# A change to a kernel

A Trainium2 kernel in raw Bass. Each change is traced through the code before it is run; then its result is given, and at the end why.

## The inputs

From the reference program:

~~~python
D_MODEL = 2048
BATCH = 1
SEQ = 256
DEPTH = 2
N_MIXERS = 2
N_HEADS = 16
HEAD_DIM = D_MODEL // N_HEADS
DSA_KV_HEADS = 4
DSA_GROUP = N_HEADS // DSA_KV_HEADS
IDX_HEADS = 16
IDX_DIM = 128
TOPK_MAX = 256
Q_BLOCK = 128
D_FF = 5632
CONV_WIDTH = 3
ROPE_THETA = 10000.0
NORM_EPS = 1e-6
N_A_LAYERS = (DEPTH + 1) // 2
N_B_LAYERS = DEPTH // 2
DSA_Q_COLS = N_HEADS * HEAD_DIM
DSA_KV_COLS = DSA_KV_HEADS * HEAD_DIM
DSA_QI_COLS = IDX_HEADS * IDX_DIM
DSA_KI_COLS = IDX_DIM
DSA_WI_COLS = IDX_HEADS
DSA_IN_COLS = DSA_Q_COLS + 2 * DSA_KV_COLS + DSA_QI_COLS + DSA_KI_COLS + DSA_WI_COLS
kernel_name = "hybrid_stickbreaking_dsa_convffn"
_drawn_inputs = setup_inputs
def setup_inputs(seed: int = 0) -> dict:
    key = jax.random.key(seed)
    ks = jax.random.split(key, 16)
    f32 = jnp.float32
    def nrm(k, shape, fan_in):
        return jax.random.normal(k, shape, f32) * (fan_in ** -0.5)
    def gain(k, shape):
        return 1.0 + 0.02 * jax.random.normal(k, shape, f32)
    return {
        "x": jax.random.normal(ks[0], (BATCH, SEQ, D_MODEL), f32),
        "attn_norm_g": gain(ks[1], (DEPTH, D_MODEL)),
        "ffn_norm_g": gain(ks[2], (DEPTH, D_MODEL)),
        "sb_w_qkv": nrm(ks[3], (N_A_LAYERS, D_MODEL, 3 * N_HEADS * HEAD_DIM), D_MODEL),
        "sb_w_o": nrm(ks[4], (N_A_LAYERS, N_HEADS * HEAD_DIM, D_MODEL), N_HEADS * HEAD_DIM),
        "dsa_w_in": nrm(ks[5], (N_B_LAYERS, D_MODEL, DSA_IN_COLS), D_MODEL),
        "dsa_q_norm_g": gain(ks[6], (N_B_LAYERS, HEAD_DIM)),
        "dsa_k_norm_g": gain(ks[7], (N_B_LAYERS, HEAD_DIM)),
        "dsa_ik_norm_g": gain(ks[8], (N_B_LAYERS, IDX_DIM)),
        "dsa_w_o": nrm(ks[9], (N_B_LAYERS, N_HEADS * HEAD_DIM, D_MODEL), N_HEADS * HEAD_DIM),
        "ffn_w_up": nrm(ks[10], (DEPTH, D_MODEL, 2 * D_FF), D_MODEL),
        "ffn_conv_w": nrm(ks[11], (DEPTH, CONV_WIDTH, 2 * D_FF), CONV_WIDTH),
        "ffn_conv_b": 0.01 * jax.random.normal(ks[12], (DEPTH, 2 * D_FF), f32),
        "ffn_w_down": nrm(ks[13], (DEPTH, D_FF, D_MODEL), D_FF),
    }
def setup_inputs(seed=0):
    import zlib
    import numpy as np
    out = dict(_drawn_inputs(seed))
    spreads = {}
    factors = {'dsa_q_norm_g': 8.0, 'dsa_k_norm_g': 8.0, 'dsa_ik_norm_g': 3.512, 'ffn_conv_b': 3.808}
    for name, (base, spread) in spreads.items():
        noise = np.random.default_rng([zlib.crc32(name.encode()), seed]).standard_normal(out[name].shape)
        drawn = base * np.exp(spread * noise) if base else spread * noise
        out[name] = __import__('jax').numpy.asarray(drawn.astype(out[name].dtype))
    for name, factor in factors.items():
        out[name] = (out[name] * factor).astype(out[name].dtype)
    return out
~~~

## The kernel

This version passes the check below. Parts that the changes do not touch are left out, as marked.

~~~python
from contextlib import ExitStack
import numpy as np
import concourse.bass as bass
from concourse import mybir
F32 = mybir.dt.float32
F32R = mybir.dt.float32r
ALU = mybir.AluOpType
ACT = mybir.ActivationFunctionType
AX = mybir.AxisListType
P = 128
D = 2048
T = 256
KT = D // P
FF = 5632
FT = FF // P
NH = 16
# ... lines 17 to 22 left out
WI_SCALE = float(P) ** -0.5 * float(NH) ** -0.5
BIG = 1e30
PIECE = 1024
RING = 4
QKV0 = PAIRS * 12
WO = 4 * 8
UPG = FF // 512
UP = UPG * 16
DN = 4 * (FT // 2)
BASE_L1 = QKV0 + WO + UP + DN
L1_QI0 = BASE_L1
L1_KI = L1_QI0 + 4
L1_QI = L1_KI + 4
L1_V = L1_QI + 4 * (PAIRS - 1)
L1_K = L1_V + 8
# ... lines 38 to 51 stand in the diff
        def sem(name):
            return ctx.enter_context(nc.semaphore(name))
        psum = ctx.enter_context(nc.psum_tensor("psum", [P, 8, 512], F32))
# ... lines 55 to 71 stand in the diff
        idr = sb("idr", [P, P], F32R, att_ctx)
        with ExitStack() as l0:
# ... lines 74 to 81 left out
            v_hl = sb("v_hl", [P, 2, 2, T], F32R, l0)
# ... lines 83 to 90 left out
        v_all = sb("v_all", [P, 2, 512], F32, l1)
# ... lines 92 to 118 left out
        wi_s = sb("wi_s", [P, 2, NH], F32, l1)
# ... lines 120 to 132 stand in the diff
        up_sum = sem("up_sum")
        qb_copied, kb_copied, q_sum, k_sum = sem("qb_copied"), sem("kb_copied"), sem("q_sum"), sem("k_sum")
        q_scaled, k_scaled, q_hi, k_hi = sem("q_scaled"), sem("k_scaled"), sem("q_hi"), sem("k_hi")
        q_ready, k_ready, v_hi, v_ready = sem("q_ready"), sem("k_ready"), sem("v_hi"), sem("v_ready")
        sp_sum, sp_hi, aw_exp, aw_hi = sem("sp_sum"), sem("sp_hi"), sem("aw_exp"), sem("aw_hi")
        z_ready, az_ready, e_ready, l_ready, sp_ready = (sem(n) for n in ("z_ready", "az_ready", "e_ready", "l_ready", "sp_ready"))
        la_ready, a_ready, o_ready = sem("la_ready"), sem("a_ready"), sem("o_ready")
        att_hi, att_ready = sem("att_hi"), sem("att_ready")
        v1_ready, vcur_ready = sem("v1_ready"), sem("vcur_ready")
        tables_ready = sem("tables_ready")
        wi_copied, wi_sum, wi_turned, rcs_s, wis_ready = (sem(n) for n in ("wi_copied", "wi_sum", "wi_turned", "rcs_s", "wis_ready"))
        rb_copied, rb_sum, rb_u, rb_sq = sem("rb_copied"), sem("rb_sum"), sem("rb_u"), sem("rb_sq")
        ms_ready, ln_ready, rsn_ready = sem("ms_ready"), sem("ln_ready"), sem("rsn_ready")
        terms, roped, qr_ready = sem("terms"), sem("roped"), sem("qr_ready")
        lg_ready, rl_ready, sc_half, sc_ready = sem("lg_ready"), sem("rl_ready"), sem("sc_half"), sem("sc_ready")
        topk_s = sem("topk_step")
# ... lines 149 to 154 stand in the diff
        cos_t, sin_t = cst[:, C_COS:C_COS + T], cst[:, C_SIN:C_SIN + T]
        THREE = ((0, 0), (0, 1), (1, 0))
        at, width = (0, 128), (128, 256)
        def f32(ap):
# ... lines 159 to 164 stand in the diff
        @block.sync
        def _(sp_q):
            for n in range(RING):
                sp_q.dma_start(raw[:, n, :], wg[:, n, :]).then_inc(raw_full[n], 16)
            loops = (NPIECES - RING) // RING
            with sp_q.Fori(0, loops) as i:
                for s in range(RING):
                    sp_q.wait_ge(lo_ready, i * RING + s + 1)
                    sp_q.dma_start(raw[:, s, :], wg[:, bass.ds(i * RING + RING + s, 1), :]).then_inc(raw_full[s], 16)
            for n in range(RING * (loops + 1), NPIECES):
                sp_q.wait_ge(lo_ready, n - RING + 1)
                sp_q.dma_start(raw[:, n % RING, :], wg[:, n, :]).then_inc(raw_full[n % RING], 16)
# ... lines 177 to 186 stand in the diff
                if c >= NPIECES:
                    return
                act.wait_ge(raw_full[c % RING], times(i, 16 * per // RING) + 16 * (c // RING + 1))
# ... lines 190 to 215 stand in the diff
                        if head and g == 0:
                            head(e)
                        split(base + g * per + e + RING)
# ... lines 219 to 239 stand in the diff
                    act.wait_ge(a_ready, j)
# ... lines 241 to 244 left out
                act.copy(aw_hl[:, :, 0, :], aw[:, :, :]).then_inc(aw_hi, 1)
            def l0_out(j):
                act.wait_ge(o_ready, j + 1)
                act.copy(att[:, bass.ds(2 * j, 2), 0:T], psum[:, 7, :].rearrange("p (h t) -> p h t", h=2)).then_inc(att_hi, 1)
            def l0_pair(j, i, per, first):
                for e in range(12):
                    split((0 if i is not None else 12 * j) + e + RING, i, per)
# ... lines 252 to 259 stand in the diff
                    if e == 3:
                        act.wait_ge(piece_used, n0 + 4)
                        if not first:
                            act.wait_ge(q_ready, j)
                        act.copy(tq[:, :, :], psum[:, 0:2, T:2 * T]).then_inc(qb_copied, 1)
                    if e == 7:
                        act.wait_ge(piece_used, n0 + 8)
# ... lines 267 to 275 left out
                    if e == 9:
# ... lines 277 to 283 left out
                        act.activation(az[:, :, :], az[:, :, :], ACT.Ln, bias=1.0).then_inc(l_ready, 1)
                    if e == 11:
# ... lines 286 to 288 left out
                        act.copy(sp_hl[:, :, 0, :], sp[:, :, :]).then_inc(sp_hi, 1)
# ... lines 290 to 298 stand in the diff
            act.copy(tri_r[:, :], tri)
            act.copy(neg_r[:, :], neg_one)
            act.copy(sbm_r[:, :], cst[:, C_SBM:C_SBM + P]).then_inc(id_ready, 1)
# ... lines 302 to 304 left out
            def l0_tail(e):
# ... lines 306 to 312 left out
            def up_slot(layer, i, e, base):
                val = int(e >= 15)
# ... lines 315 to 319 left out
                if e in (8, 16):
                    act.wait_ge(up_scaled, u + 1)
                    for k in range(4):
                        last = act.activation(conv[:, k, :], upad[:, k, 0:T], ACT.Identity,
                                              scale=conv_scalars(layer, i, val, k, 0), bias=conv_scalars(layer, i, val, k, 3))
                    last.then_inc(tap0, 1)
                if e == 10:
                    act.wait_ge(tap2, u + 1)
                    act.activation(gates[:, :, :], conv[:, :, :], ACT.Silu).then_inc(silu_ready, 1)
                if e == 19:
                    act.wait_ge(gated, f + 1)
                    act.copy(hid[:, bass.ds(4 * i, 4), 0:T], gates[:, :, :]).then_inc(h_hi, 1)
            def mlp_layer(layer):
                base = BASE_WO[layer] + WO
                m = 1 + 2 * layer
# ... lines 335 to 343 stand in the diff
                with act.Fori(0, UPG) as i:
# ... lines 345 to 367 left out
            def exps(t):
                act.wait_ge(nm_ready, t + 1)
                for h in range(2):
                    for th in range(2):
                        c = slice(at[th], at[th] + width[th])
                        last = act.activation(pr[:, h, c], psum[:, 6 + h, c], ACT.Exp, bias=nmx[:, th, h:h + 1], scale=ATT_SCALE,
                                              accum_out=sums[:, th, h:h + 1])
                last.then_inc(p_ready, 1)
            def prt_copy(t):
                act.wait_ge(tr_ready, t + 1)
                act.copy(prt[:, :, :], psum[:, 6:8, 0:384]).then_inc(pt_ready, 1)
            def out_hi(t):
                act.wait_ge(av_ready, t + 1)
                act.copy(att[:, bass.ds(2 * t, 2), 0:T], psum[:, 4, :].rearrange("p (h t) -> p h t", h=2)).then_inc(att_hi, 1)
            def set_v(g):
                act.copy(v_cur[:, :, :], v_all[:, :, bass.ds(g * P, P)]).then_inc(vcur_ready, 1)
# ... lines 384 to 398 stand in the diff
            act.copy(wi_t[:, :], psum[:, 3, T:2 * T]).then_inc(wi_copied, 1)
            def block1(B, i, per, par, nb, prev_norm, t_relu, t_soft, t_av, base, v_g=None):
# ... lines 401 to 420 left out
            for e in range(8):
                if e % 4 == 0:
                    relu(6 + e // 4)
# ... lines 424 to 430 stand in the diff
            block1(11, None, 0, 0, 3, (2, 2), None, None, None, L1_Q)
# ... lines 432 to 441 left out
            def l1_tail(e):
# ... lines 443 to 454 left out
        def _(dve):
            def split(c, i=None, per=0):
                if c >= NPIECES:
# ... lines 458 to 482 stand in the diff
                        if head and g == 0:
                            head(e)
# ... lines 485 to 496 stand in the diff
                dve.tensor_tensor(dst[:, :, T:2 * T], psum[:, 7, :].rearrange("p (h t) -> p h t", h=2), f32(dst[:, :, 0:T]),
# ... lines 498 to 503 left out
            def l0_pair(j, i, per, first):
# ... lines 505 to 513 stand in the diff
                        l0_aw_lo(j - 1)
                    if e == 3 and not first:
# ... lines 516 to 527 left out
                    if e == 10:
                        dve.wait_ge(l_ready, j + 1)
                        dve.scalar_tensor_tensor(out=sp[:, :, :], in0=psum[:, 5:7, 0:384], scalar=0.0, in1=az[:, :, :],
                                                 op0=ALU.max, op1=ALU.add).then_inc(sp_sum, 1)
                    if e == 11:
                        dve.wait_ge(sp_hi, j + 1)
# ... lines 534 to 540 stand in the diff
            with dve.Fori(1, PAIRS) as i:
                l0_pair(i, i, 12, False)
            def l0_tail(e):
# ... lines 544 to 550 left out
            def up_slot(layer, i, e):
                val = int(e >= 15)
                u = 2 * UPG * layer + 2 * i + val
                f = UPG * layer + i
# ... lines 555 to 561 stand in the diff
                    for j, done in ((1, tap1), (2, tap2)):
# ... lines 563 to 570 left out
                if e == 20:
                    dve.wait_ge(h_hi, f + 1)
                    dst = hid[:, bass.ds(4 * i, 4), :]
                    dve.tensor_tensor(dst[:, :, T:2 * T], gates[:, :, :], f32(dst[:, :, 0:T]), ALU.subtract).then_inc(h_ready, 1)
            def mlp_layer(layer):
                base = BASE_WO[layer] + WO
                m = 1 + 2 * layer
                if layer == 0:
# ... lines 579 to 590 stand in the diff
                        up_slot(layer, i, e)
                out_groups(base + UP, FT // 2, 2 + 2 * layer, 7)
            mlp_layer(0)
            def evac(B, bank0, nh, nb):
                dve.wait_ge(rb_copied, B + 1)
                dve.tensor_tensor(tu[:, 0:nh, :], psum[:, bank0:bank0 + nh, 0:T], tu[:, 0:nh, :], ALU.add).then_inc(rb_sum, 1)
# ... lines 597 to 622 left out
            def rope_prev(B, kind, nb=None, parts=(0, 1)):
                if kind == "ki":
                    rope(B, 1, nb, rope_c[:, 2, :], rope_s[:, 2, :], ki[:, :].unsqueeze(1))
                elif kind == "qi":
                    first = isinstance(B, int) and B == 0
# ... lines 628 to 693 left out
            def index_weights():
# ... lines 695 to 708 stand in the diff
                        dve.tensor_scalar(rope_c[:, n, :], cos_t, vecs[:, V_DSA + n:V_DSA + n + 1], None, ALU.mult)
                        last = dve.tensor_scalar(rope_s[:, n, :], sin_t, vecs[:, V_DSA + n:V_DSA + n + 1], None, ALU.mult)
                    last.then_inc(tables_ready, 1)
                    dve.tensor_scalar(cmask2[:, :], cmask, -BIG, None, ALU.add).then_inc(tables_ready, 1)
# ... lines 713 to 716 left out
            evac(0, 0, 2, None)
# ... lines 718 to 728 stand in the diff
            def block1(B, i, per, par, nb, prev, t_score, t_soft, t_av, base, extra=None):
# ... lines 730 to 778 left out
            def l1_tail(e):
# ... lines 780 to 788 left out
        def _(pe):
            def mm(o, lhsT, rhs, start=False):
                return pe.matmul(o, lhsT, rhs, start=start, stop=True, skip_group_check=True)
            def proj(c, i, per, bank0, act_in, kts, k0_, cols, first):
                pe.wait_ge(lo_ready, times(i, per) + c + 1)
                s = c % RING
                for ct in range(cols // P):
                    for kk in range(kts):
                        w = slice(kk * cols + ct * P, kk * cols + (ct + 1) * P)
                        k = k0_ + kk
                        mm(psum[:, bank0 + ct, :], w_hi[:, s, w], act_in[:, k, :], first and kk == 0)
                        last = mm(psum[:, bank0 + ct, 0:T], w_lo[:, s, w], act_in[:, k, 0:T])
                last.then_inc(piece_used, 1)
            def proj_tokens(c, i, per, places, kts, k0_, cols, first):
                pe.wait_ge(lo_ready, times(i, per) + c + 1)
                s = c % RING
                for kk in range(kts):
                    w = slice(kk * cols, (kk + 1) * cols)
                    for th in range(2):
                        k = k0_ + kk
                        new = first and kk == 0 and places[th][1]
                        x_hi, x_lo = xg[:, k, th * P:(th + 1) * P], xg[:, k, T + th * P:T + (th + 1) * P]
                        mm(places[th][0], x_hi, w_hi[:, s, w], new)
# ... lines 812 to 838 stand in the diff
                if not (isinstance(j, int) and j == 0):
# ... lines 840 to 867 left out
            def l0_pair(j, i, per, first):
                c0 = 0 if i is not None else 12 * j
                for e in range(12):
                    kind, q = e // 4, e % 4
                    if first and kind == 0:
                        pe.wait_ge(xg_ready, q + 1)
                    if q == 0 and not first:
                        pe.wait_ge((q_ready, k_ready, v_ready)[kind], j)
                    if kind < 2:
                        proj(c0 + e, i, per, 2 * kind, xg, 4, 4 * q, 256, q == 0)
                    else:
# ... lines 879 to 885 stand in the diff
                    if e == 9:
                        if first:
# ... lines 888 to 892 left out
            def l0_tail(e):
# ... lines 894 to 897 left out
            def wo0_ready(e):
# ... lines 899 to 923 stand in the diff
                pe.wait_ge(rb_sq, nb + 1)
                if not (isinstance(nb, int) and nb == 0):
                    pe.wait_ge(rsn_ready, nb)
                mm(psum[:, 5, 0:nh * T], avg_h, usq[:, 0:nh, :], True).then_inc(ms_ready, 1)
# ... lines 928 to 966 left out
            def block1(B, i, per, par, prev_nh, prev_nb, t_log, t_score, g_score, t_tr, n_v, base):
# ... lines 968 to 973 left out
                for e in range(4):
# ... lines 975 to 981 left out
                    if e == 3:
                        if t_log is not None:
                            logits(t_log)
                        if t_tr is not None:
# ... lines 986 to 1000 stand in the diff
                block1(4 + 2 * i, i, 8, 0, 2, None, 2 * i + 2, None, None, None, None, L1_QI + 8)
# ... lines 1002 to 1014 left out
            def l1_tail(e):
# ... lines 1016 to 1024 left out
                    values(7, 4)
            def wo1_ready(e):
# ... lines 1027 to 1040 stand in the diff
    c[:, C_ID:C_ID + P] = np.eye(P)
    c[:, C_SBM:C_SBM + P] = np.where(s[:, None] >= s[None, :], -BIG, 0.0)
    causal = np.where(s[None, :] > s[:, None], -BIG, 0.0)
    c[:, C_CM:C_CM + P] = causal
    c[:, C_CM + 2 * P:C_CM + 3 * P] = causal
    inv = (1.0 / (np.float32(10000.0) ** (np.arange(0, P, 2, dtype=np.float32) / np.float32(P)))).astype(np.float32)
# ... lines 1047 to 1053 stand in the diff
    import concourse.bacc as bacc
    from concourse.bass_utils import run_bass_kernel_spmd
# ... lines 1056 to 1062 left out
    q, k, v, qi, kk, wi = np.split(win, np.cumsum([D, kv, kv, D, P]), axis=1)
    def mlp(layer):
        up = a["up"][layer]
        both = np.concatenate([_pieces(up[:, :FF], 2, 512), _pieces(up[:, FF:], 2, 512)], axis=1)
        return flat(both, _pieces(a["dn"][layer], 2, 512))
    qip = _pieces(qi, 4, 256)
    w_all = np.concatenate(
        flat(np.concatenate(qkv, axis=1), _pieces(a["wo0"][0], 2, 512)) + mlp(0)
# ... lines 1071 to 1076 left out
    taps = taps.reshape(2, 4, 2, UPG, 4, P).transpose(5, 0, 3, 2, 4, 1).reshape(P, -1)
    dsa = [a[n][0] for n in ("qg", "kg", "ig")]
# ... lines 1079 to 1084 stand in the diff
    }
# ... lines 1086 to 1093 stand in the diff
~~~

## The check

Each version is built for the chip and then run in the instruction-level simulator with its race detector on. The run must end, and the outputs must be finite and agree with the reference within bounds. A version can fail by a data race, a semaphore race, a deadlock, NaN or inf, wrong values, a read of memory that it has not written, or a refusal by the build. The simulator fills memory that was never written with NaN and refuses most reads of bytes that still belong to an earlier tile.

## Change 1, to the kernel above

~~~diff
--- before.py
+++ after.py
@@ -38,14 +38,15 @@
 L1_Q = L1_K + 8
 BASE_WO = (QKV0, L1_Q + 4 * PAIRS)
 NPIECES = BASE_WO[1] + WO + UP + DN
-GROUPS = 4 + 2 * UPG + 4
+OUT_BANK = (0, 2, 0, 6)
+TURN_BANK = 4
 V_GAIN = 0
 V_CONV = 4 * KT
 V_DSA = V_CONV + 2 * UPG * 32
 NV = V_DSA + 3
 C_TRI, C_ONE, C_AVG, C_ID, C_SBM, C_CM, C_COS, C_SIN = 0, 128, 256, 384, 512, 640, 1024, 1280
 NC = 1536
-def build(nc, x_in, w_all, vecs_in, consts_in, out):
+def build(nc, x_in, xtok_in, w_all, vecs_in, consts_in, out):
     with ExitStack() as ctx:
         def sb(name, shape, dt=F32, to=ctx):
             return to.enter_context(nc.sbuf_tensor(name, shape, dt))
@@ -55,17 +56,22 @@
         raw = sb("raw", [P, RING, PIECE])
         w_hi = sb("w_hi", [P, RING, PIECE], F32R)
         w_lo = sb("w_lo", [P, RING, PIECE], F32R)
-        xres = sb("xres", [P, KT, T])
+        xtok = sb("xtok", [P, 2, D])
         xg = sb("xg", [P, KT, 2 * T], F32R)
         vecs = sb("vecs", [P, NV + 1])
-        avg_d = sb("avg_d", [P, P])
-        rs = sb("rs", [P, T + 2])
+        idn = sb("idn", [P, 2, P])
+        rs = sb("rs", [P, T])
+        ss = sb("ss", [P, 2, 4])
+        ssum = sb("ssum", [P, 2])
+        rs_tok = sb("rs_tok", [P, 2])
         part = sb("part", [P, 4, T])
         upad = sb("upad", [P, 4, T + 2])
         conv = sb("conv", [P, 4, T])
         gates = sb("gates", [P, 4, T])
         with ExitStack() as mlp:
             hid = sb("hid", [P, FT, 2 * T], F32R, mlp)
+        with ExitStack() as head:
+            x_feat = sb("x_feat", [P, KT, T], F32, head)
         att_ctx = ctx.enter_context(ExitStack())
         att = sb("att", [P, NH, 2 * T], F32R, att_ctx)
         cst = sb("cst", [P, NC], F32, att_ctx)
@@ -120,13 +126,15 @@
         rcs = sb("rcs", [P, 2], F32, l1)
         raw_full = [sem(f"raw_full{s}") for s in range(RING)]
         hi_ready, lo_ready, piece_used = sem("hi_ready"), sem("lo_ready"), sem("piece_used")
-        gains_in, vecs_in_s, avg_in, cst_in = sem("gains_loaded"), sem("vecs_loaded"), sem("avg_loaded"), sem("cst_loaded")
+        gains_in, vecs_in_s, idn_in, cst_in = sem("gains_loaded"), sem("vecs_loaded"), sem("idn_loaded"), sem("cst_loaded")
         x_loaded = [sem(f"x_loaded{g}") for g in range(4)]
+        xtok_loaded = [sem(f"xtok_loaded{g}") for g in range(4)]
         stored, pads_zero, ones_set = sem("stored"), sem("pads_zero"), sem("ones_set")
-        acc_free, b_copied = sem("acc_free"), sem("b_copied")
+        acc_free, half_done, x_turned = sem("acc_free"), sem("half_done"), sem("x_turned")
         x_ready, sq_ready, sqsum_ready = sem("x_ready"), sem("sq_ready"), sem("sqsum_ready")
         xhi_ready, xg_ready = sem("xhi_ready"), sem("xg_ready")
         stat_ready, root_ready, rs_ready = sem("stat_ready"), sem("root_ready"), sem("rs_ready")
+        rt_ready, diag_ready = sem("rt_ready"), sem("diag_ready")
         rsq_ready, id_ready = sem("rsq_ready"), sem("id_ready")
         ub_copied, up_scaled, tap0, tap1, tap2 = sem("ub_copied"), sem("up_scaled"), sem("tap0"), sem("tap1"), sem("tap2")
         silu_ready, gated, h_hi, h_ready = sem("silu_ready"), sem("gated"), sem("h_hi"), sem("h_ready")
@@ -149,6 +157,8 @@
         s_ready, mx_ready, nm_ready, p_ready, rc_ready, pn_ready = (sem(n) for n in ("s_ready", "mx_ready", "nm_ready", "p_ready", "rc_ready", "pn_ready"))
         tr_ready, pt_ready, av_ready = sem("tr_ready"), sem("pt_ready"), sem("av_ready")
         wg = w_all.rearrange("n p k -> p n k")
+        eye, one = idn[:, 0, :], idn[:, 1, :]
+        diag = gates[:, 0, :]
         tri, neg_one = cst[:, C_TRI:C_TRI + P], cst[:, C_ONE:C_ONE + P]
         avg_h, ident = cst[:, C_AVG:C_AVG + P], cst[:, C_ID:C_ID + P]
         cmask = cst[:, C_CM:C_CM + 384]
@@ -159,6 +169,8 @@
             return ap.bitcast(F32)
         def gain(m, tile):
             return vecs[:, bass.ds(V_GAIN + m * KT + tile, 1)]
+        def turned(kk):
+            return psum[:, TURN_BANK + kk // 2, (kk % 2) * T:(kk % 2 + 1) * T]
         def times(i, n):
             return 0 if i is None else i * n
         block = ctx.enter_context(nc.Block())
@@ -177,10 +189,14 @@
         @block.gpsimd
         def _(pool):
             pool.memset(upad[:, :, 0:2], 0.0).then_inc(pads_zero, 1)
-            for g in range(4):
+            for g in range(3):
+                c = slice(512 * g, 512 * (g + 1))
                 pool.wait_ge(x_ready, 12 + g + 1)
-                pool.dma_start(out[:, 4 * g:4 * g + 4, :], xres[:, 4 * g:4 * g + 4, :]).then_inc(stored, 16)
-            pool.wait_ge(stored, 64)
+                pool.dma_start(out[:, :, c], xtok[:, :, c]).then_inc(stored, 16)
+            for th in range(2):
+                pool.wait_ge(x_ready, 16 + th)
+                pool.dma_start(out[:, th, 1536:], xtok[:, th, 1536:]).then_inc(stored, 16)
+            pool.wait_ge(stored, 80)
         @block.scalar
         def _(act):
             def split(c, i=None, per=0):
@@ -190,26 +206,29 @@
                 if c >= RING or i is not None:
                     act.wait_ge(piece_used, times(i, per) + c - RING + 1)
                 act.copy(w_hi[:, c % RING, :], raw[:, c % RING, :]).then_inc(hi_ready, 1)
-            def norm(m, g):
-                n = 4 * m + g
+            def norm_hi(m, g):
                 if m == 0:
                     split(g)
                     act.wait_ge(x_loaded[g], 16)
                 else:
-                    act.wait_ge(x_ready, n - 4 + 1)
+                    act.wait_ge(x_turned, 4 * (m - 1) + g + 1)
                 for k in range(4):
-                    act.activation(xg[:, 4 * g + k, 0:T], xres[:, 4 * g + k, :], ACT.Copy, scale=gain(m, 4 * g + k)).then_inc(xhi_ready, 1)
-                if not (m == 0 and g == 0):
-                    act.wait_ge(sqsum_ready, n)
-                act.activation(conv[:, :, :], xres[:, 4 * g:4 * g + 4, :], ACT.Square).then_inc(sq_ready, 1)
-            def root(m, bank):
-                act.wait_ge(stat_ready, m + 1)
-                act.activation(rs[:, :], psum[:, bank, 0:T + 2], ACT.Sqrt, bias=eps_ap).then_inc(root_ready, 1)
-            def copy_b(group, bank0, last_piece):
-                act.wait_ge(piece_used, last_piece + 1)
-                if group:
-                    act.wait_ge(x_ready, group)
-                act.copy(part[:, :, :], psum[:, bank0:bank0 + 4, T:2 * T]).then_inc(b_copied, 1)
+                    src = turned(k) if m else x_feat[:, 4 * g + k, :]
+                    act.activation(xg[:, 4 * g + k, 0:T], src, ACT.Copy, scale=gain(m, 4 * g + k)).then_inc(xhi_ready, 1)
+            def squares(m, g):
+                if m == 0:
+                    act.wait_ge(xtok_loaded[g], 16)
+                else:
+                    act.wait_ge(x_ready, 4 * (m - 1) + g + 1)
+                if m or g:
+                    act.wait_ge(sq_ready, 4 * m + g)
+                for th in range(2):
+                    src = xtok[:, th, 512 * g:512 * (g + 1)].rearrange("p (a b) -> p a b", a=2)
+                    last = act.activation(conv[:, 2 * th:2 * th + 2, :], src, ACT.Square, accum_out=ss[:, th, g:g + 1])
+                last.then_inc(sq_ready, 1)
+            def root(m):
+                act.wait_ge(sqsum_ready, m + 1)
+                act.activation(ssum[:, :], ssum[:, :], ACT.Sqrt, bias=eps_ap, scale=1.0 / D).then_inc(root_ready, 1)
             def out_groups(base, per, m, e0=0, tail=None, head=None):
                 for g in range(4):
                     for e in range(e0 if g == 0 else 0, per):
@@ -219,21 +238,24 @@
                         if tail and g == 0:
                             tail(e)
                         if g and e == 0 and m < 4:
-                            norm(m, g - 1)
-                    copy_b(4 * (m - 1) + g, 4 * (g % 2), base + g * per + per - 1)
+                            squares(m, g - 1)
+                        if g and e == 2 and m < 4:
+                            norm_hi(m, g - 1)
             eps_ap = vecs[:, NV:NV + 1]
             act.dma_start(vecs[:, 0:V_CONV], vecs_in[:, 0:V_CONV]).then_inc(gains_in, 16)
-            act.dma_start(xres[:, 0:4, :], x_in[:, 0:4, :]).then_inc(x_loaded[0], 16)
-            for g in range(1, 4):
-                act.dma_start(xres[:, 4 * g:4 * g + 4, :], x_in[:, 4 * g:4 * g + 4, :]).then_inc(x_loaded[g], 16)
-            act.dma_start(avg_d[:, :], consts_in[:, NC:NC + P]).then_inc(avg_in, 16)
+            for g in range(4):
+                act.dma_start(x_feat[:, 4 * g:4 * g + 4, :], x_in[:, 4 * g:4 * g + 4, :]).then_inc(x_loaded[g], 16)
+            for g in range(4):
+                c = slice(512 * g, 512 * (g + 1))
+                act.dma_start(xtok[:, :, c], xtok_in[:, :, c]).then_inc(xtok_loaded[g], 16)
+            act.dma_start(idn[:, :, :], consts_in[:, NC:NC + 2 * P].rearrange("p (a b) -> p a b", a=2)).then_inc(idn_in, 16)
             act.dma_start(vecs[:, V_CONV:], vecs_in[:, V_CONV:]).then_inc(vecs_in_s, 16)
             act.dma_start(cst[:, :], consts_in[:, 0:NC]).then_inc(cst_in, 16)
             act.preload_act_table_set("natural_log_exp_and_others")
             for g in range(4):
                 if g == 0:
                     act.wait_ge(gains_in, 16)
-                norm(0, g)
+                norm_hi(0, g)
             def l0_ab(j):
                 act.wait_ge(la_ready, j + 1)
                 if not isinstance(j, int) or j > 0:
@@ -252,8 +274,11 @@
                     n0 = 12 * j
                     if e == 1 and not first:
                         l0_ab(j - 1)
+                    if e < 2 and first:
+                        squares(0, 2 * e)
+                        squares(0, 2 * e + 1)
                     if e == 2 and first:
-                        root(0, 7)
+                        root(0)
                         act.preload_act_table_set("natural_log_exp_and_others")
                     if e == 3 and not first:
                         l0_out(j - 1)
@@ -290,9 +315,9 @@
                         act.wait_ge(piece_used, n0 + 12)
                         if not first:
                             act.wait_ge(o_ready, j)
-                        act.wait_ge(rs_ready, 1)
+                        act.wait_ge(rt_ready, 1)
                         for st in range(2):
-                            last = act.activation(v_hl[:, st, 0, :], psum[:, 4, st * T:(st + 1) * T], ACT.Copy, scale=rs[:, T + st:T + st + 1])
+                            last = act.activation(v_hl[:, st, 0, :], psum[:, 4, st * T:(st + 1) * T], ACT.Copy, scale=rs_tok[:, st:st + 1])
                         last.then_inc(v_hi, 1)
             act.wait_ge(cst_in, 16)
             act.copy(idr[:, :], ident)
@@ -335,9 +360,11 @@
                 for e in range(7):
                     split(base + e + RING)
                     if e == 0:
-                        norm(m, 3)
-                    if e == 4:
-                        root(m, 4)
+                        squares(m, 3)
+                    if e == 1:
+                        norm_hi(m, 3)
+                    if e == 2:
+                        root(m)
                         act.preload_act_table_set("silu_and_others")
                 if layer == 0:
                     act.wait_ge(vecs_in_s, 16)
@@ -384,15 +411,17 @@
             for e in range(4):
                 split(L1_QI0 + e + RING)
                 if e == 0:
-                    norm(2, 3)
+                    squares(2, 3)
+                if e == 1:
+                    norm_hi(2, 3)
+                if e == 2:
                     act.wait_ge(cst_in, 32)
                     act.copy(idr[:, :], ident).then_inc(id_ready, 1)
+                    root(2)
+                    act.preload_act_table_set("natural_log_exp_and_others")
             evac(0, 0, 2, L1_QI0 + 3, None)
             for e in range(4):
                 split(L1_KI + e + RING)
-                if e == 0:
-                    root(2, 4)
-                    act.preload_act_table_set("natural_log_exp_and_others")
                 if e == 1:
                     evac(1, 2, 1, L1_KI + 1, 0)
             act.wait_ge(piece_used, L1_KI + 4)
@@ -424,7 +453,7 @@
                 split(L1_V + e + RING)
             act.wait_ge(piece_used, L1_V + 8)
             for st in range(2):
-                last = act.activation(v_all[:, st, :], psum[:, 2 + st, :], ACT.Copy, scale=rs[:, T + st:T + st + 1])
+                last = act.activation(v_all[:, st, :], psum[:, 2 + st, :], ACT.Copy, scale=rs_tok[:, st:st + 1])
             last.then_inc(v1_ready, 1)
             block1(9, None, 0, 0, 1, None, None, None, None, L1_K)
             block1(10, None, 0, 1, 2, (1, 2), None, None, None, L1_K + 4)
@@ -458,25 +487,45 @@
                     return
                 dve.wait_ge(hi_ready, times(i, per) + c + 1)
                 dve.tensor_tensor(w_lo[:, c % RING, :], raw[:, c % RING, :], f32(w_hi[:, c % RING, :]), ALU.subtract).then_inc(lo_ready, 1)
-            def norm(m, g):
+            def norm_lo(m, g):
                 n = 4 * m + g
                 if m == 0:
                     split(g)
                 for k in range(4):
                     dve.wait_ge(xhi_ready, 4 * n + k + 1)
-                    last = dve.scalar_tensor_tensor(out=xg[:, 4 * g + k, T:2 * T], in0=xres[:, 4 * g + k, :], scalar=gain(m, 4 * g + k),
+                    src = turned(k) if m else x_feat[:, 4 * g + k, :]
+                    last = dve.scalar_tensor_tensor(out=xg[:, 4 * g + k, T:2 * T], in0=src, scalar=gain(m, 4 * g + k),
                                                     in1=f32(xg[:, 4 * g + k, 0:T]), op0=ALU.mult, op1=ALU.subtract)
                 last.then_inc(xg_ready, 1)
-                dve.wait_ge(sq_ready, n + 1)
-                dve.tensor_reduce(gates[:, g, :], conv[:, :, :].rearrange("p k t -> p t k"), AX.X, ALU.add).then_inc(sqsum_ready, 1)
+            def sum_squares(m):
+                dve.wait_ge(sq_ready, 4 * (m + 1))
+                dve.tensor_reduce(ssum[:, :], ss[:, :, :], AX.X, ALU.add).then_inc(sqsum_ready, 1)
             def recip(m):
                 dve.wait_ge(root_ready, m + 1)
-                dve.reciprocal(rs[:, :], rs[:, :]).then_inc(rs_ready, 1)
-            def add_group(o, g, bank0):
-                dve.wait_ge(b_copied, o + 1)
-                dve.tensor_tensor(part[:, :, :], psum[:, bank0:bank0 + 4, 0:T], part[:, :, :], ALU.add).then_inc(acc_free, 1)
-                dve.wait_ge(acc_free, GROUPS * (o // 8) + (4 + 2 * UPG) * (o // 4 % 2) + g + 1)
-                dve.tensor_tensor(xres[:, 4 * g:4 * g + 4, :], xres[:, 4 * g:4 * g + 4, :], part[:, :, :], ALU.add).then_inc(x_ready, 1)
+                dve.reciprocal(rs_tok[:, :], ssum[:, :]).then_inc(rt_ready, 1)
+                if m == 0:
+                    dve.wait_ge(idn_in, 16)
+                dve.wait_ge(rt_ready, m + 1)
+                for th in range(2):
+                    last = dve.tensor_scalar(diag[:, th * P:(th + 1) * P], eye, rs_tok[:, th:th + 1], None, ALU.mult)
+                last.then_inc(diag_ready, 1)
+            def spread(m, bank):
+                dve.wait_ge(stat_ready, m + 1)
+                dve.tensor_copy(rs[:, :], psum[:, bank, 0:T]).then_inc(rs_ready, 1)
+                dve.wait_ge(rs_ready, m + 1)
+            def add_group(o, g, last_piece):
+                c = slice(512 * g, 512 * (g + 1))
+                b = OUT_BANK[g]
+                if o == 15:
+                    dve.wait_ge(half_done, 1)
+                    dve.tensor_tensor(xtok[:, 0, c], psum[:, b, :], xtok[:, 0, c], ALU.add).then_inc(x_ready, 1)
+                    dve.wait_ge(piece_used, last_piece + 1)
+                    dve.tensor_tensor(xtok[:, 1, c], psum[:, b + 1, :], xtok[:, 1, c], ALU.add).then_inc(x_ready, 1)
+                    return
+                if o < 4:
+                    dve.wait_ge(xtok_loaded[g], 16)
+                dve.wait_ge(piece_used, last_piece + 1)
+                dve.tensor_tensor(xtok[:, :, c], psum[:, b:b + 2, :], xtok[:, :, c], ALU.add).then_inc(x_ready, 1)
             def out_groups(base, per, m, e0=0, tail=None, head=None):
                 for g in range(4):
                     for e in range(e0 if g == 0 else 0, per):
@@ -485,12 +534,12 @@
                         split(base + g * per + e + RING)
                         if tail and g == 0:
                             tail(e)
-                        if g and e == 1 and m < 4:
-                            norm(m, g - 1)
-                    add_group(4 * (m - 1) + g, g, 4 * (g % 2))
+                        if g and e == 2 and m < 4:
+                            norm_lo(m, g - 1)
+                    add_group(4 * (m - 1) + g, g, base + g * per + per - 1)
             dve.wait_ge(gains_in, 16)
             for g in range(4):
-                norm(0, g)
+                norm_lo(0, g)
             def l0_out(j):
                 dve.wait_ge(att_hi, j + 1)
                 dst = att[:, bass.ds(2 * j, 2), :]
@@ -505,9 +554,12 @@
                 n0 = None if i is not None else 12 * j
                 for e in range(12):
                     split((0 if i is not None else 12 * j) + e + RING, i, per)
+                    if e == 1 and first:
+                        sum_squares(0)
                     if e == 2 and first:
                         recip(0)
-                        dve.wait_ge(rs_ready, 1)
+                    if e == 3 and first:
+                        spread(0, 7)
                         dve.tensor_scalar(rsq[:, :], rs[:, 0:T], ATT_SCALE, None, ALU.mult).then_inc(rsq_ready, 1)
                         dve.wait_ge(rsq_ready, 1)
                     if e == 1 and not first:
@@ -534,7 +586,7 @@
                         dve.tensor_tensor(sp_hl[:, :, 1, :], sp[:, :, :], f32(sp_hl[:, :, 0, :]), ALU.subtract).then_inc(sp_ready, 1)
                         dve.wait_ge(v_hi, j + 1)
                         for st in range(2):
-                            last = dve.scalar_tensor_tensor(out=v_hl[:, st, 1, :], in0=psum[:, 4, st * T:(st + 1) * T], scalar=rs[:, T + st:T + st + 1],
+                            last = dve.scalar_tensor_tensor(out=v_hl[:, st, 1, :], in0=psum[:, 4, st * T:(st + 1) * T], scalar=rs_tok[:, st:st + 1],
                                                             in1=f32(v_hl[:, st, 0, :]), op0=ALU.mult, op1=ALU.subtract)
                         last.then_inc(v_ready, 1)
             l0_pair(0, None, 0, True)
@@ -555,7 +607,7 @@
                 if e in (7, 15):
                     dve.wait_ge(ub_copied, u + 1)
                     dve.tensor_tensor(part[:, :, :], psum[:, 4 * val:4 * val + 4, 0:T], part[:, :, :], ALU.add).then_inc(acc_free, 1)
-                    dve.wait_ge(acc_free, GROUPS * layer + 4 + 2 * i + val + 1)
+                    dve.wait_ge(acc_free, u + 1)
                     dve.tensor_tensor(upad[:, :, 2:T + 2], part[:, :, :], over_heads(rs[:, 0:T], 4), ALU.mult).then_inc(up_scaled, 1)
                 if e in (9, 17):
                     dve.wait_ge(tap0, u + 1)
@@ -579,12 +631,14 @@
                     dve.wait_ge(pads_zero, 1)
                     dve.wait_ge(vecs_in_s, 16)
                 for e in range(7):
+                    split(base + e + RING)
                     if e == 1:
-                        norm(m, 3)
-                    split(base + e + RING)
-                    if e == 4:
+                        norm_lo(m, 3)
+                        sum_squares(m)
+                    if e == 3:
                         recip(m)
-                        dve.wait_ge(rs_ready, m + 1)
+                    if e == 5:
+                        spread(m, TURN_BANK)
                 with dve.Fori(0, UPG) as i:
                     for e in range(7, 23):
                         split(base + e + RING, i, 16)
@@ -695,14 +749,18 @@
                 dve.wait_ge(wi_turned, 1)
                 dve.wait_ge(rcs_s, 1)
                 for th in range(2):
-                    last = dve.tensor_scalar(wi_s[:, th, :], psum[:, 4, th * P:th * P + NH], rs[:, T + th:T + th + 1], rcs[:, th:th + 1],
+                    last = dve.tensor_scalar(wi_s[:, th, :], psum[:, 4, th * P:th * P + NH], rs_tok[:, th:th + 1], rcs[:, th:th + 1],
                                              ALU.mult, ALU.mult)
                 last.then_inc(wis_ready, 1)
                 dve.wait_ge(wis_ready, 1)
             for e in range(4):
+                split(L1_QI0 + e + RING)
                 if e == 1:
-                    norm(2, 3)
-                split(L1_QI0 + e + RING)
+                    norm_lo(2, 3)
+                    sum_squares(2)
+                if e == 3:
+                    recip(2)
+                    dve.tensor_scalar(rcs[:, :], rs_tok[:, :], WI_SCALE, None, ALU.mult).then_inc(rcs_s, 1)
                 if e == 2:
                     dve.wait_ge(cst_in, 32)
                     for n in range(3):
@@ -718,11 +776,9 @@
             for e in range(4):
                 split(L1_KI + e + RING)
                 if e == 0:
-                    recip(2)
-                    dve.wait_ge(rs_ready, 3)
-                    dve.tensor_scalar(rcs[:, :], rs[:, T:T + 2], WI_SCALE, None, ALU.mult).then_inc(rcs_s, 1)
                     rope_prev(0, "qi")
                 if e == 1:
+                    spread(2, TURN_BANK)
                     evac(1, 2, 1, 0)
             dve.wait_ge(wi_copied, 1)
             dve.tensor_tensor(wi_t[:, :], psum[:, 3, 0:T], wi_t[:, :], ALU.add).then_inc(wi_sum, 1)
@@ -812,27 +868,46 @@
                         mm(places[th][0], x_hi, w_lo[:, s, w])
                         last = mm(places[th][0], x_lo, w_hi[:, s, w])
                 last.then_inc(piece_used, 1)
+            def proj_out(c, b, src, k0_, first, split_end):
+                pe.wait_ge(lo_ready, c + 1)
+                s = c % RING
+                for th in range(2):
+                    for kk in range(2):
+                        w = slice(kk * 512, (kk + 1) * 512)
+                        x_hi = src[:, k0_ + kk, th * P:(th + 1) * P]
+                        x_lo = src[:, k0_ + kk, T + th * P:T + (th + 1) * P]
+                        mm(psum[:, b + th, :], x_hi, w_hi[:, s, w], first and kk == 0)
+                        mm(psum[:, b + th, :], x_hi, w_lo[:, s, w])
+                        last = mm(psum[:, b + th, :], x_lo, w_hi[:, s, w])
+                    if split_end and th == 0:
+                        last.then_inc(half_done, 1)
+                last.then_inc(piece_used, 1)
             def stat(m, bank):
-                pe.wait_ge(sqsum_ready, 4 * (m + 1))
-                if m == 0:
-                    pe.wait_ge(avg_in, 16)
+                pe.wait_ge(diag_ready, m + 1)
+                mm(psum[:, bank, 0:T], one, diag, True).then_inc(stat_ready, 1)
+            def turn(m, g):
+                pe.wait_ge(x_ready, 4 * (m - 1) + g + 1)
+                pe.wait_ge(xg_ready, 4 * m + g)
+                for kk in range(4):
+                    for th in range(2):
+                        k = 4 * g + kk
+                        last = pe.transpose(turned(kk)[:, th * P:(th + 1) * P], xtok[:, th, k * P:(k + 1) * P], eye)
+                last.then_inc(x_turned, 1)
+            def out_groups(base, m, per, src, ready, tail=None):
                 for g in range(4):
-                    mm(psum[:, bank, 0:T], avg_d[:, :], gates[:, g, :], g == 0)
-                for th in range(2):
-                    for g in range(4):
-                        last = mm(psum[:, bank, T + th:T + th + 1], gates[:, g, th * P:(th + 1) * P], avg_d[:, 0:1])
-                last.then_inc(stat_ready, 1)
-            def out_groups(base, layer, per, src, n0, ready, tail=None):
-                for g in range(4):
-                    n = GROUPS * layer + n0 + g
-                    if g >= 2 or n0:
-                        pe.wait_ge(acc_free, n - 1)
+                    o = 4 * (m - 1) + g
+                    if m % 2 == 0 and g < 2:
+                        pe.wait_ge(acc_free, UPG * m - 1 + g)
+                    if g == 2:
+                        pe.wait_ge(x_ready, o - 1)
                     for e in range(per):
                         if g == 0:
                             ready(e)
-                        proj(base + g * per + e, None, 0, 4 * (g % 2), src, 2, 2 * e, 512, e == 0)
+                        proj_out(base + g * per + e, OUT_BANK[g], src, 2 * e, e == 0, o == 15 and e == per - 1)
                         if tail and g == 0:
                             tail(e)
+                        if g and e == 1 and m < 4:
+                            turn(m, g - 1)
             def l0_logits(j):
                 pe.wait_ge(q_ready, j + 1)
                 pe.wait_ge(k_ready, j + 1)
@@ -879,7 +954,7 @@
                         proj_tokens(c0 + e, i, per, ((psum[:, 4, 0:T], True), (psum[:, 4, T:2 * T], False)), 4, 4 * q, 256, q == 0)
                     if e == 1 and not first:
                         l0_tri(j - 1)
-                    if e == 2 and first:
+                    if e == 3 and first:
                         stat(0, 7)
                     if e == 3 and not first:
                         l0_av(j - 1)
@@ -899,25 +974,29 @@
                 if e == 0:
                     pe.wait_ge(k_ready, PAIRS)
                 pe.wait_ge(att_ready, e + 1)
-            out_groups(BASE_WO[0], 0, 8, att, 0, wo0_ready, l0_tail)
+            out_groups(BASE_WO[0], 1, 8, att, wo0_ready, l0_tail)
             def up_body(layer, i, fi, base, m):
                 for e in range(16):
-                    if e % 8 == 0:
-                        pe.wait_ge(acc_free, GROUPS * layer + 3 + 2 * i + e // 8)
+                    if m is None and e % 8 == 0:
+                        pe.wait_ge(acc_free, 2 * UPG * layer - 1 + 2 * i + e // 8)
+                    if m is not None and e == 0:
+                        pe.wait_ge(x_ready, 4 * (m - 1) + 3)
                     if m is not None and e < 8 and e % 2 == 0:
                         pe.wait_ge(xg_ready, 4 * m + e // 2 + 1)
                     if m is not None and e == 8:
-                        pe.wait_ge(root_ready, m + 1)
+                        pe.wait_ge(rs_ready, m + 1)
                     proj(base + e, fi, 16, 4 * (e // 8), xg, 2, 2 * (e % 8), 512, e % 8 == 0)
+                    if m is not None and e == 0:
+                        turn(m, 3)
                     if m is not None and e == 4:
-                        pe.wait_ge(acc_free, GROUPS * layer + 4)
-                        stat(m, 4)
+                        pe.wait_ge(xg_ready, 4 * m + 4)
+                        stat(m, TURN_BANK)
             def mlp_layer(layer):
                 base = BASE_WO[layer] + WO
                 up_body(layer, 0, None, base, 1 + 2 * layer)
                 with pe.Fori(1, UPG) as i:
                     up_body(layer, i, i, base, None)
-                out_groups(base + UP, layer, FT // 2, hid, 4 + 2 * UPG,
+                out_groups(base + UP, 2 + 2 * layer, FT // 2, hid,
                            lambda e: pe.wait_ge(h_ready, UPG * layer + e // 2 + 1))
             mlp_layer(0)
             def mean_squares(nh, nb):
@@ -986,15 +1065,16 @@
                             values(t_tr, n_v)
                         if t_score is not None:
                             scores(t_score, g_score)
-            pe.wait_ge(acc_free, GROUPS - 1)
+            pe.wait_ge(x_ready, 7)
             for e in range(4):
                 pe.wait_ge(xg_ready, 8 + e + 1)
                 proj(L1_QI0 + e, None, 0, 0, xg, 4, 4 * e, 256, e == 0)
+                if e == 0:
+                    turn(2, 3)
             for e in range(4):
                 proj(L1_KI + e, None, 0, 2 + e // 2, xg, 8, 8 * (e % 2), P, e % 2 == 0)
                 if e == 0:
-                    pe.wait_ge(acc_free, GROUPS)
-                    stat(2, 4)
+                    stat(2, TURN_BANK)
             block1(2, None, 0, 0, 1, 0, 0, None, None, None, None, L1_QI)
             with pe.Fori(0, 3) as i:
                 block1(3 + 2 * i, i, 8, 1, 2, None, 2 * i + 1, None, None, None, None, L1_QI + 4)
@@ -1027,14 +1107,14 @@
                 if e == 0:
                     pe.wait_ge(rb_sum, 19)
                 pe.wait_ge(att_ready, PAIRS + e + 1)
-            out_groups(BASE_WO[1], 1, 8, att, 0, wo1_ready, l1_tail)
+            out_groups(BASE_WO[1], 3, 8, att, wo1_ready, l1_tail)
             mlp_layer(1)
 def _pieces(w, kts, cols):
     k, n = w.shape
     return w.reshape(k // (P * kts), kts, P, n // cols, cols).transpose(3, 0, 2, 1, 4).reshape(n // cols, k // (P * kts), P, PIECE)
 def _constants():
     s = np.arange(P)
-    c = np.zeros((P, NC + P), np.float32)
+    c = np.zeros((P, NC + 2 * P), np.float32)
     c[:, C_TRI:C_TRI + P] = -(s[:, None] >= s[None, :]).astype(np.float32)
     c[:, C_ONE:C_ONE + P] = -1.0
     c[:, C_AVG:C_AVG + P] = 1.0 / P
@@ -1047,7 +1127,8 @@
     ang = (np.arange(T, dtype=np.float32)[:, None] * inv[None, :]).T
     c[:, C_COS:C_COS + T] = np.concatenate([np.cos(ang), np.cos(ang)])
     c[:, C_SIN:C_SIN + T] = np.concatenate([np.sin(ang), -np.sin(ang)])
-    c[:, NC:NC + P] = 1.0 / D
+    c[:, NC:NC + P] = np.eye(P)
+    c[:, NC + P:NC + 2 * P] = 1.0
     return c
 def kernel(x, attn_norm_g, ffn_norm_g, sb_w_qkv, sb_w_o, dsa_w_in, dsa_q_norm_g, dsa_k_norm_g, dsa_ik_norm_g, dsa_w_o,
            ffn_w_up, ffn_conv_w, ffn_conv_b, ffn_w_down):
@@ -1079,6 +1160,7 @@
     vecs = np.concatenate(gains + [taps, np.stack(dsa, axis=1), np.full((P, 1), EPS, np.float32)], axis=1)
     ins = {
         "x_in": a["x"][0].T.reshape(KT, P, T).transpose(1, 0, 2),
+        "xtok_in": a["x"][0].reshape(2, P, D).transpose(1, 0, 2),
         "w_all": w_all,
         "vecs_in": vecs,
         "consts_in": _constants(),
@@ -1086,8 +1168,8 @@
     ins = {n: np.ascontiguousarray(v) for n, v in ins.items()}
     nc = bacc.Bacc("TRN2", target_bir_lowering=False, num_devices=1)
     aps = {n: nc.dram_tensor(n, v.shape, F32, kind="ExternalInput").ap() for n, v in ins.items()}
-    out = nc.dram_tensor("out_t", (P, KT, T), F32, kind="ExternalOutput").ap()
+    out = nc.dram_tensor("out_t", (P, 2, D), F32, kind="ExternalOutput").ap()
     build(nc, **aps, out=out)
     r = run_bass_kernel_spmd(nc, [ins], core_ids=[0])
     o = r.results[0]["out_t"]
-    return np.ascontiguousarray(o.transpose(2, 1, 0).reshape(1, T, D))
+    return np.ascontiguousarray(o.transpose(1, 0, 2).reshape(1, T, D))
~~~

### Trace

1. Hunks in order:
- `GROUPS` is dropped; `OUT_BANK = (0, 2, 0, 6)` and `TURN_BANK = 4` arrive.
- SBUF: `xres` becomes `xtok` [P,2,2048]. `idn`, `ss`, `ssum`, `rs_tok` are new. `x_feat` [P,16,256] sits in a stack closed at once.
- Semaphores: `xtok_loaded`, `idn_in`, `half_done`, `x_turned`, `rt_ready`, `diag_ready` are new. `b_copied` and `avg_in` go.
- `diag` aliases `gates[:, 0, :]`; `turned(kk)` names halves of banks 4 and 5.
- Pool stores five parts and waits for 80.
- ACT: `norm` splits into `norm_hi` and `squares`; `root` works on `ssum`; `copy_b` goes.
- DVE: `norm_lo`, `sum_squares`, `recip`, `spread`, and `add_group` straight from PSUM.
- PE: `proj_out`, `stat`, `turn`, new `out_groups` and `up_body` waits, layer 1 head.
- Host: identity and ones constants, token-major input and output.

2. Memory of `x_feat`. It is 16*256*4 = 16384 bytes; `att`, next from the same start, is 16*512*4 = 32768. So `x_feat` lies inside `att`, clear of `cst`. `att` is first written by `l0_out(0)` after `o_ready` 1. PE reaches that only past its `xg_ready` 1..4 waits, and `norm_lo(0, g)` raises those after the last `x_feat` reads. `xtok` and `idn` are outside the overlays.

3. Token-major projection. For th, `x_hi` is [128,128] stationary and `w_hi[:, s, w]` is 128x512 moving. The output is one whole bank, `b + th`. `start` is set once per bank per group, at e = 0, kk = 0. The three hi/lo products accumulate. `add_group` adds banks b, b+1 as [P,2,512] to `xtok[:, :, c]`, so shapes and columns agree.

4. Bank reuse in `out_groups`. m = 1: group 0 uses 0-1, group 1 uses 2-3. At g = 2, o = 2, the wait is `x_ready` 1, the add of group 0. Group 3 uses 6-7, after `att_ready` 8 at e = 7 of group 0. m = 2: `UPG * m - 1 + g` gives `acc_free` 21 and 22; `acc_free` now rises only in `up_slot`, 22 per layer, so banks 0-3 and then 4-7 are evacuated. m = 4: 43 and 44. In `up_body`, i = 1, layer 1: 23 and 24. Middle trip i = 5, layer 0: 9 and 10, the evacuations of i = 4. Last trip i = 10: 19 and 20. The DVE self-wait `u + 1` matches these counts.

5. Turning. `turn(m, g)` waits for `x_ready` 4(m-1)+g+1 and `xg_ready` 4m+g. For m = 1, g = 0: 1 and 4; g = 3: 4 and 7. The second wait means DVE finished reading the previous turn, and DVE itself followed every `xhi_ready` of ACT. A transpose of `xtok[:, th, k*P:]` gives features on partitions and tokens th*128 on. Its operands are fp32 SBUF and its output is fp32 PSUM, which is legal.

6. Could ACT and DVE meet in one bank here? `norm_hi` raises `xhi_ready` after each k. So DVE may read `turned(0)` in bank 4 while ACT reads `turned(1)`, also bank 4. Nothing orders that pair, and the next pair in bank 5 is alike. The Trainium skill, under PSUM, says such reads on one bank and quadrant collide on silicon, reads against reads included. The bytes are only read, and disjoint, so values carry no ordering hazard. Whether the simulator counts two reads as a conflict is not shown. This stays open as the main risk.

7. Start-up. ACT e = 0 and 1 do the four `squares`; DVE e = 1 sums at `sq_ready` 4; ACT e = 2 roots; DVE e = 2 writes `rs_tok` and `diag`. PE does `stat(0, 7)` after piece 3. DVE e = 3 needs `hi_ready` 8, from ACT's split of piece 7, which needs `piece_used` 4, raised before the stat. No cycle. `rsq` follows `rs_ready`, and the value path waits for `rt_ready` 1. The `eps_ap` read keeps its place in pair 0, behind `cst_in` 16.

8. MLP head, m = 1. PE does piece 0 at `x_ready` 3, then `turn(1, 3)` at `x_ready` 4. ACT e = 1 does `norm_hi(1, 3)`; DVE e = 1 reaches `xg_ready` 8 and `sqsum_ready` 2. ACT e = 2 roots, and DVE e = 3 makes `diag`. PE waits after piece 4; DVE e = 3 needs ACT's split of base+7, which needs piece base+3 used, so it proceeds. `spread` at e = 5 needs piece base+5, issued after the stat. At e = 8 PE waits for `rs_ready` 2, freeing bank 4; banks 6-7 were freed by `x_ready` 4. The same order holds for m = 3.

9. Layer 1 head. `x_ready` 7 frees banks 0-3. `turn(2, 3)` comes after piece 0, `norm_lo(2, 3)` at e = 1, `recip(2)` at e = 3, `stat(2, 4)` after the first `L1_KI` piece, and `spread` before `evac(1, ...)`. Does `rope_prev(0, "qi")`, now before `spread`, need `rs`? `evac(0, 0, 2, None)` has no norm, and `index_weights` multiplies by `rs_tok` and by `rcs`, itself `rs_tok` scaled. So the query's factor is carried there. The `rope` body is omitted.

10. Reused small buffers. The statistic ones(T) times `diag` gives `rs_tok[j, th]` in column th*128+j on all partitions. `diag` is read before `stat_ready`, and Silu writes `gates` only after `up_scaled`, behind `spread`. `ss` is rewritten only after a later `x_ready` from DVE. `conv` in `squares` is guarded by `sq_ready` 4m+g, and before tap0 by `sqsum_ready`. `sqrt(ssum / D + eps)` is the right scale.

11. In-place `xtok`. The add of group g for m+1 follows `sq_ready` 4(m+1) through `sum_squares`, and follows `turn` through a later `piece_used`; the Trainium skill says matmuls complete in program order.

12. End. At o = 15 DVE reads bank 6 after `half_done` while PE writes bank 7. `x_ready` ends at 17; Pool waits for 13, 14, 15, 16, 17, and 5*16 = 80 matches. The host layout is inverse to the input's.

13. Weighing. No cycle, missing producer or wrong scale was found. The riskiest new access is the overlapping ACT and DVE read of `turned(k)`. Its data are protected by `pe.wait_ge(xg_ready, 4 * m + g)`; only a read-against-read bank rule could refuse it. The forecast is a pass, with a bank conflict as the chief alternative.

Verdict before the run: it passes the check (chance of passing: 68 in 100).

### Result

The version failed with a data race.

~~~text
PsumBankConflict: PSUM bank conflict (core 0): DVE READ(psum) and the earlier Activation READ(psum) both use PSUM bank 4, partitions 0-31, and nothing orders them: the earlier instruction is Activation instruction #260 and engine DVE is only synchronized with Activation instructions through #259.
Prior Instruction I-411 : ACT Activation out=[dt.float32r@xg_set+512:[[8192, 128], [1, 256]]] in=[dt.float32@psum_set+2304:[[4096, 128], [1, 256]], 0, dt.float32@vecs_set+17:[[772, 128], [1, 1]], 0] func=ActivationFunctionType.Copy  update:S[xhi_ready]++1
Current Instruction I-2289 : DVE TensorScalarPtr wait:S[xhi_ready]>=17 out=[dt.float32r@xg_set+256:[[8192, 128], [1, 256]]] in=[dt.float32@psum_set+2048:[[4096, 128], [1, 256]], dt.float32@vecs_set+16:[[772, 128], [1, 1]], dt.float32@xg_set:[[8192, 128], [1, 256]]] op0=AluOpType.mult reverse0=False op1=AluOpType.subtract reverse1=False apply_transpose=False is_tensor_scalar_addr=False is_scalar_tensor_tensor=True is_tensor_tensor_scan=False negate_second_output=False 
~~~

## Trying a fix

Step 6 found it. `xhi_ready>=17` is n = 4, k = 0: DVE reads `turned(0)` at 2048 while Activation #260 reads `turned(1)` at 2304, both bank 4. With m nonzero, `norm_lo` must await all four ACT reads, covering bank 5 too.

~~~diff
--- before.py
+++ after.py
@@ -493,5 +493,5 @@
                     split(g)
                 for k in range(4):
-                    dve.wait_ge(xhi_ready, 4 * n + k + 1)
+                    dve.wait_ge(xhi_ready, 4 * n + (4 if m else k + 1))
                     src = turned(k) if m else x_feat[:, 4 * g + k, :]
                     last = dve.scalar_tensor_tensor(out=xg[:, 4 * g + k, T:2 * T], in0=src, scalar=gain(m, 4 * g + k),
~~~

ACT raises `xhi_ready` four times per group without waiting for DVE in between, so the higher count adds no cycle. It orders all ACT reads of banks 4 and 5 before the DVE reads. The next ACT reads follow `x_turned`, which follows `xg_ready`. With m = 0 the source is SBUF and the old wait stays. The main risk is a second fault that this early conflict hid, such as one in the left-out layer 1 lines. Chance of passing: 77 in 100.

The patched version passed the check.

The run confirms that awaiting all four ACT copies clears the message and that no further fault shows in the check; the patched version was not run on a chip. The patch cures the fault with more order than needed: for m nonzero, DVE's bank 4 reads also wait for ACT's bank 5 reads, where `4 * n + 2` would do. That gives up the overlap of the engines on different banks.

## Why change 1 failed

The deciding rule is in the message and in the Trainium skill's PSUM page: two engines may not use one bank and quadrant at once, reads included. By its measurements on trn2, overlapping ScalarE and VectorE reads raise `PSUM_COLLISION` and mostly return wrong data. On a chip the values could be wrong if the reads overlap; this kernel was not run on a chip. The passing kernel read `xres` in SBUF, where no PSUM bank is shared.

The trace in hindsight. Step 6 found the exact pair and correctly said that nothing orders it, then failed to draw the verdict. It stated that "The bytes are only read, and disjoint, so values carry no ordering hazard". That is false: the PSUM page it cites says colliding reads mostly return wrong data, disjoint columns included. It also left open whether the check counts two reads. The check's text does not name a PSUM bank conflict, but the page names reads against reads as an error, so the unordered pair called for a forecast of failure.

Step 13 repeated the error. It said the data "are protected by `pe.wait_ge(xg_ready, 4 * m + g)`", but that line orders PE's next transposes after DVE's reads and says nothing about ACT against DVE within one group.

The semaphore counts in steps 4, 5, 7, 8 and 12 hold on recount, and the patched version, which leaves them as they were, passed.

To carry over. When a change lets two of TensorE, ScalarE and VectorE access PSUM, map each index to its bank and quadrant, and check that each pair of their accesses to one bank and quadrant is ordered, whether or not the bytes are the same. Two reads count.
